# A change to a kernel

A Trainium2 kernel in Tile. Each change is traced through the code before it is run; then its result is given, and at the end why.

## The inputs

From the reference program:

~~~python
D_MODEL = 1024
BATCH = 1
SEQ = 512
DEPTH = 2
CHUNK = 64
QBLK = 128
POOL_WIDTH = D_MODEL
POOL_GROUPS = 4
POOL_GROUP = POOL_WIDTH // POOL_GROUPS
POOL_WINDOWS = (2, 4, 8, 16)
DIFF_QK_DIM = 128
DIFF_V_DIM = 2 * DIFF_QK_DIM
DIFF_HEADS = D_MODEL // DIFF_V_DIM
DIFF_QK_WIDTH = DIFF_HEADS * 2 * DIFF_QK_DIM
DIFF_V_WIDTH = DIFF_HEADS * DIFF_V_DIM
ROT_DIM = DIFF_QK_DIM // 4
ROPE_THETA = 500000.0
N_BRANCHES = 2
IN_WIDTH = POOL_WIDTH + 2 * DIFF_QK_WIDTH + DIFF_V_WIDTH + N_BRANCHES * D_MODEL
FFN_HIDDEN = -(-8 * D_MODEL // (3 * 256)) * 256
NORM_EPS = 1e-6
HEAD_DIM = 64
BRANCH_WIDTH = D_MODEL
N_BRANCH = 3
SSM_INNER = BRANCH_WIDTH
SSM_HEAD_DIM = 64
SSM_HEADS = SSM_INNER // SSM_HEAD_DIM
SSM_GROUPS = 4
SSM_HEADS_PER_GROUP = SSM_HEADS // SSM_GROUPS
SSM_STATE = 128
SSM_CONV_DIM = SSM_INNER + 2 * SSM_GROUPS * SSM_STATE
CONV_WIDTH = 4
SSD_CHUNK = 128
SWA_HEADS = BRANCH_WIDTH // HEAD_DIM
SWA_KV_HEADS = 4
SWA_GROUP = SWA_HEADS // SWA_KV_HEADS
def setup_inputs(seed=0):
    out = dict(first_inputs(seed))
    for name, value in second_inputs(seed + 1).items():
        if name != "x":
            out[name + "_2"] = value
    return out
def setup_inputs(seed=0):
    import zlib
    import numpy as np
    out = dict(_drawn_inputs(seed))
    spreads = {}
    factors = {'q_norm_g': 5.807,
     'k_norm_g': 5.933,
     'lam_k2': 4.165,
     'subln_g': 4.354,
     'pool_scale': 4.314,
     'norm2_g': 2.721,
     'conv_b_2': 41.787,
     'sinks_2': 64.0,
     'gate_bias_2': 15.19,
     'norm_w_2': 3.75,
     'd_skip_2': 64.0,
     'ssm_norm_w_2': 5.798,
     'f_bias_2': 64.0}
    for name, (base, spread) in spreads.items():
        noise = np.random.default_rng([zlib.crc32(name.encode()), seed]).standard_normal(out[name].shape)
        drawn = base * np.exp(spread * noise) if base else spread * noise
        out[name] = __import__('jax').numpy.asarray(drawn.astype(out[name].dtype))
    for name, factor in factors.items():
        out[name] = (out[name] * factor).astype(out[name].dtype)
    return out
~~~

## The kernel

This version passes the check below. Parts that the changes do not touch are left out, as marked.

~~~python
import math
from contextlib import ExitStack
import numpy as np
import concourse.bass as bass
import concourse.tile as tile
from concourse import mybir
F32 = mybir.dt.float32
F32R = mybir.dt.float32r
BF16 = mybir.dt.bfloat16
AF = mybir.ActivationFunctionType
ALU = mybir.AluOpType
AX = mybir.AxisListType.X
P = 128
S = 512
D = 1024
KT = D // P
TT = S // P
WK = 2
NG = 6
NA = 4
NT = 2
NSA = 3
EPS = 1e-6
NEG = -1e30
HID = 2816
FFN_GROUPS = ((0, 8), (8, 8), (16, 6))
def const_arrays():
    f = np.float32
    ar = np.arange(P)
    tok = (np.arange(TT)[None, :] * P + ar[:, None]).astype(f)
    def tables(theta, rot):
        inv = (f(theta) ** (-np.arange(0, rot, 2, dtype=f) / f(rot))).astype(f)
        ang = (tok[:, :, None] * inv[None, None, :]).astype(f)
        return np.cos(ang).astype(f), np.sin(ang).astype(f)
    c1, s1 = tables(500000.0, 32)
    c2, s2 = (np.tile(t.transpose(2, 1, 0).reshape(32, S), (4, 1)) for t in tables(10000.0, 64))
    chunk = np.where((ar[:, None] < 64) & (ar[None, :] >= 64), NEG, 0.0)
    causal = np.where(ar[None, :] > ar[:, None], NEG, 0.0)
    prev = np.where(ar[None, :] > ar[:, None], 0.0, NEG)
    oneh = np.zeros((P, 16))
    for h in range(16):
        oneh[h, h] = -8.0
        oneh[32 + h, h] = -8.0
    parts = [
        ("ident", np.eye(P)),
        ("triones", np.concatenate([(ar[:, None] <= ar[None, :]) * 1.0, np.ones((P, S - P))], 1)),
        ("strict", (ar[:, None] > ar[None, :]) * 1.0),
        ("chunk", np.concatenate([np.zeros((P, S - P)), chunk], 1)),
        ("band", np.concatenate([prev, causal], 1)),
        ("inv", np.broadcast_to(1.0 / (np.arange(16) + 1.0), (P, 16))),
        ("oneh", oneh),
        ("c1", c1.reshape(P, -1)),
        ("s1", s1.reshape(P, -1)),
        ("c2", c2),
        ("s2", s2),
    ]
    return {n: np.ascontiguousarray(a, dtype=f) for n, a in parts}
def offsets(parts):
    off, o = {}, 0
    for n, w in parts:
        off[n] = (o, w)
        o += w
    return off, o
CONST_COLS = [("ident", P), ("triones", S), ("oneh", 16), ("band", 2 * P),
              ("strict", P), ("c1", 64), ("s1", 64), ("inv", 16), ("chunk", S),
              ("c2", S), ("s2", S)]
CONST_OFF, CONST_N = offsets(CONST_COLS)
CONST_KEEP = CONST_OFF["strict"][0]
CONST_BLK1 = CONST_OFF["c1"][0]
CONST_SWA = CONST_OFF["c2"][0]
COL_COLS = [("n1", 16), ("n2", 16), ("nw", 16), ("fin", 8), ("pscale", 16), ("cw", 128), ("cb", 32),
            ("gb", 48), ("qg", 2), ("kg", 2), ("sub", 4), ("ssm", 16), ("lam", 8)]
COL_OFF, COL_N = offsets(COL_COLS)
ROW_COLS = [("qg", 64), ("kg", 64), ("dtf", 64), ("alog", 32), ("dskip", 32), ("sinks", 32)]
ROW_OFF, ROW_N = offsets(ROW_COLS)
def col_arrays(a):
    def cols(v):
        return v.reshape(-1, P).T
    qg, kg = a["q_norm_g"], a["k_norm_g"]
    one = np.ones((2, 32), np.float32)
    parts = {
        "n1": cols(a["norm1_g"]), "n2": cols(a["norm2_g"]), "nw": cols(a["norm_w_2"]),
        "fin": cols(a["final_norm_w_2"]), "pscale": cols(a["pool_scale"]),
        "cw": cols(a["conv_w_2"]), "cb": cols(a["conv_b_2"]), "gb": cols(a["gate_bias_2"]),
        "qg": np.concatenate([one, qg[:, 32:]], 1).T, "kg": np.concatenate([one, kg[:, 32:]], 1).T,
        "sub": cols(a["subln_g"]), "ssm": cols(a["ssm_norm_w_2"]),
# ... lines 87 to 89 left out
def row_arrays(a):
    parts = {
        "qg": a["q_norm_g"][:, :32], "kg": a["k_norm_g"][:, :32],
        "dtf": np.concatenate([a["dt_bias_2"], a["f_bias_2"]], 1),
        "alog": a["a_log_2"], "dskip": a["d_skip_2"], "sinks": a["sinks_2"],
    }
    row = np.concatenate([parts[n].reshape(-1) for n, _ in ROW_COLS])
    return np.ascontiguousarray(np.broadcast_to(row, (P, ROW_N)))
SZ = (2048, 1024, 16, 1024, 256, 256, 1024, 1024, 1024, 1024, 16, 1024, 3072)
XBC, ZA, DT, BQ, BK, BV, BZ, CQ, CK, CV, CF, CZ, GT = (int(v) for v in np.cumsum((0,) + SZ)[:-1])
# ... lines 100 to 113 left out
W_TOTAL = 2 * (1024 * 6144 + 4 * 256 * 256 + 1024 * 1024 + 1024 * 5632 + 2816 * 1024
               + 1024 * (12832 + 96) + 3 * 1024 * 1024 + 1024 * 1024)
class Kernel:
    def __init__(self, tc, x, wts, consts, colsd, rowsd, out):
        self.tc, self.nc = tc, tc.nc
        self.x_d, self.w_d, self.c_d, self.col_d, self.row_d, self.out_d = x, wts, consts, colsd, rowsd, out
        self.plan, self.woff = [], 0
    def tt(self, out, a, b, op, eng=None):
        (eng or self.nc.vector).tensor_tensor(out, a, b, op=op)
    def mul(self, out, a, b, eng=None):
        self.tt(out, a, b, ALU.mult, eng)
    def add(self, out, a, b, eng=None):
        self.tt(out, a, b, ALU.add, eng)
    def sub(self, out, a, b, eng=None):
        self.tt(out, a, b, ALU.subtract, eng)
    def ts(self, out, a, s1, op0, s2=None, op1=None, eng=None):
        e = eng or self.nc.vector
        if s2 is None:
            e.tensor_scalar(out, a, s1, None, op0=op0)
        else:
            e.tensor_scalar(out, a, s1, s2, op0=op0, op1=op1)
    def stt(self, out, a, s, b, op0, op1):
        self.nc.vector.scalar_tensor_tensor(out, a, s, b, op0=op0, op1=op1)
    def masked(self, out, nm, sc, mask, scale, init=3e38):
        self.nc.vector.tensor_tensor_reduce(out=out, in0=sc, in1=mask, scale=-scale, scalar=init,
                                            op0=ALU.add, op1=ALU.min, accum_out=nm)
    def act(self, out, a, f, **kw):
        self.nc.scalar.activation(out, a, f, **kw)
    def mm(self, out, l, r, start, stop):
        self.nc.tensor.matmul(out, l, r, start=start, stop=stop)
    def mm3(self, out, l, r, start, stop):
        self.mm(out, l[0], r[0], start, False)
        self.mm(out, l[0], r[1], False, False)
        self.mm(out, l[1], r[0], False, stop)
    def pair(self, pool, shape, tag, bufs=1):
        return [pool.tile(shape, F32R, tag=tag + n, name=tag + n, bufs=bufs) for n in "HL"]
    def split_v(self, pool, pss, n, tag):
        v = self.pair(pool, [P, TT, n], "v")
        for i, ps in enumerate(pss):
            t = pool.tile([P, 2, n], F32, tag=tag, name="vt")
            self.mul(t, ps, self.rc[:, 2 * i:2 * i + 2].unsqueeze(2).to_broadcast([P, 2, n]))
            self.split_to(*(x[:, 2 * i:2 * i + 2] for x in v), t)
        return v
    def tr(self, out, a):
        self.nc.tensor.transpose(out, a, self.ident)
    def rpow(self, out, a):
        n = a.shape[-1]
        self.tt(out, a, self.mhalf[:, :n], ALU.pow, self.nc.gpsimd)
    def col(self, name, i):
        o, _ = COL_OFF[name]
        return self.cols[:, o + i:o + i + 1]
    def row(self, name, i, n):
        o, _ = ROW_OFF[name]
        return self.rows[:, o + i * n:o + (i + 1) * n]
    def cst(self, name):
        o, n = CONST_OFF[name]
        if o >= CONST_BLK1:
            return self.consts1[:, o - CONST_BLK1:o - CONST_BLK1 + n]
        return self.consts[:, o:o + n]
    def split(self, src, scale=None):
        H = self.act_p.tile([P, S], F32R, tag="act", name="aH")
        L = self.act_p.tile([P, S], F32R, tag="act", name="aL")
        self.split_to(H, L, src, scale)
        return H, L
    def split_to(self, H, L, src, scale=None):
        if scale is None:
            self.act(H, src, AF.Copy)
            self.sub(L, src, H.bitcast(F32))
        else:
            self.act(H, src, AF.Copy, scale=scale)
            self.stt(L, src, scale, H.bitcast(F32), ALU.mult, ALU.subtract)
    def wload(self, name, idx, rows, nr, ranges, width):
# ... lines 186 to 189 left out
        raw = self.wr_p.tile([P, WK, 256], F32, tag="wr", name="wr")
        H = self.wh_p.tile([P, WK, 256], F32R, tag="wH", name="wH")
        L = self.wl_p.tile([P, WK, 256], F32R, tag="wL", name="wL")
# ... lines 193 to 197 left out
    def halves(self, name, idx, r0, nk, ranges, width=256):
        k0 = 0
        while k0 < nk:
            n = min(WK, nk - k0)
            if callable(r0):
                rows = [seg for k in range(k0, k0 + n) for seg in r0(k)]
            else:
                rows = [(r0 + k0 * P, n * P)]
            yield k0, n, self.wload(name, idx, rows, n, ranges, width)
            k0 += n
    def proj_b(self, name, idx, ranges, acts, width=256, r0=0, late=0):
        nk = len(acts)
        w = list(self.halves(name, idx, r0, nk, ranges, width))
        out = [self.ps_mm.tile([P, S], F32, tag="mm", name="mmb") for _ in range(width // P)]
        for lo, hi in ((0, nk - late), (nk - late, nk)):
            for j, ps in enumerate(out):
                sl = slice(j * P, (j + 1) * P)
                for k0, n, (H, L) in w:
# ... lines 216 to 223 left out
    def proj_a(self, name, idx, ranges, acts):
        nk = len(acts)
        w = self.early or list(self.halves(name, idx, 0, nk, ranges))
        self.early = None
        out = []
        for i in range(2):
            ps = self.ps_mm.tile([P, 2, 256], F32, tag="mm", name="mma")
# ... lines 231 to 236 left out
                        self.mm(ps[:, t], xH[:, sl], H[:, k, :], kk == 0 and t == 0, False)
                        self.mm(ps[:, t], xL[:, sl], H[:, k, :], False, False)
                        self.mm(ps[:, t], xH[:, sl], L[:, k, :], False, kk == nk - 1 and t == 1)
            out.append(ps)
        return out
    def begin_norm(self, gname, layer, quick=False):
        self.quick = quick
        self.norm = (gname, layer)
        self.xg = []
        self.acc = self.nrm_p.tile([P, S], F32, tag="acc", name="acc")
    def finish_x(self, k, x, need_split=True, store=False):
        gname, layer = self.norm
        if store:
            self.nc.sync.dma_start(self.xs_d[k], x)
        if need_split:
            self.xg.append(self.split(x, self.col(gname, layer * KT + k)))
        if k == 0:
            self.act(self.acc, x, AF.Square)
        else:
            sq = self.nrm_p.tile([P, S], F32, tag="sq", name="sq")
            self.act(sq, x, AF.Square)
            self.add(self.acc, self.acc, sq, None if self.quick else self.nc.gpsimd)
        if k == KT - 1:
            self.finish_norm()
    def finish_norm(self):
        ps = self.ps_tp.tile([P, S], F32, tag="tp", name="ssq")
        for t in range(TT):
            self.mm(ps[:, t:t + 1], self.acc[:, t * P:(t + 1) * P], self.ones[:, :1], True, True)
        ms = self.nrm_p.tile([P, TT], F32, tag="ms", name="ms")
        self.ts(ms, ps[:, :TT], 1.0 / D, ALU.mult, EPS, ALU.add)
        self.rc = self.nrm_p.tile([P, TT], F32, tag="rc", name="rc", bufs=2)
        self.rpow(self.rc, ms)
        self.rh = self.nrm_p.tile([P, TT], F32, tag="rh", name="rh", bufs=2)
        self.ts(self.rh, self.rc, 0.5, ALU.mult)
        dg = self.nrm_p.tile([P, TT, P], F32, tag="sq", name="dg")
        self.mul(dg, self.ident.unsqueeze(1).to_broadcast([P, TT, P]),
                 self.rc.unsqueeze(2).to_broadcast([P, TT, P]))
        pb = self.ps_tp.tile([P, S], F32, tag="tp", name="rB_ps")
        self.mm(pb, self.ones, dg.rearrange("p t c -> p (t c)"), True, True)
        self.rB = self.nrm_p.tile([P, S], F32, tag="rB", name="rB", bufs=2)
        self.act(self.rB, pb, AF.Copy)
    def setup(self, ctx):
        tc, nc = self.tc, self.nc
        pool = lambda n, b, **kw: ctx.enter_context(tc.tile_pool(name=n, bufs=b, **kw))
        cp = pool("const", 1)
        self.cp = cp
        self.act_p = pool("actp", 33)
        self.wr_p, self.wh_p, self.wl_p = pool("wrp", 3), pool("whp", 6), pool("wlp", 6)
        self.nrm_p = pool("nrm", 1)
        self.ps_mm = pool("psmm", 3, space=bass.MemoryType.PSUM)
        self.ps_sc = pool("pssc", 2, space=bass.MemoryType.PSUM)
        self.ps_tp = pool("pstp", 3, space=bass.MemoryType.PSUM)
        self.xs_d = nc.dram_tensor("x_mid", (KT, P, S), F32, kind="Internal").ap()
        self.cols = cp.tile([P, COL_N], F32, name="cols")
        n1 = COL_OFF["n1"][1]
        nc.sync.dma_start(self.cols[:, :n1], self.col_d[:, :n1])
        self.ones = cp.tile([P, P], F32, name="ones")
        nc.vector.memset(self.ones, 1.0)
        self.act(self.ones, self.ones, AF.Copy)
    def setup2(self, wp):
        tc, nc, cp = self.tc, self.nc, self.cp
        n1 = COL_OFF["n1"][1]
        nc.sync.dma_start(self.cols[:, n1:], self.col_d[:, n1:])
        o, n = COL_OFF["pscale"]
        self.ts(self.cols[:, o:o + n], self.cols[:, o:o + n], 0.5, ALU.mult)
        self.consts1 = wp.tile([P, CONST_SWA - CONST_BLK1], F32, name="consts1")
        nc.sync.dma_start(self.consts1, self.c_d[:, CONST_BLK1:CONST_SWA])
        self.consts = cp.tile([P, CONST_KEEP], F32, name="consts")
        nc.sync.dma_start(self.consts, self.c_d[:, :CONST_KEEP])
        self.rows = cp.tile([P, ROW_N], F32, name="rows")
        nc.sync.dma_start(self.rows, self.row_d)
        self.ident = self.cst("ident")
        self.mhalf = cp.tile([P, 16], F32, name="mhalf")
        nc.vector.memset(self.mhalf, -0.5)
        self.identb = cp.tile([P, P], BF16, name="identb")
        nc.vector.tensor_copy(self.identb, self.ident)
        self.causal = cp.tile([P, P], BF16, name="causal")
        self.strict = cp.tile([P, P], F32R, name="strictr")
        self.oneh = cp.tile([64, 16], F32R, name="onehr")
        strict = self.wr_p.tile([P, WK, 256], F32, tag="wr", name="strict")[:, 0, :P]
        nc.sync.dma_start(strict, self.c_d[:, CONST_KEEP:CONST_BLK1])
        nc.vector.tensor_copy(self.causal, self.cst("band")[:, P:])
        nc.scalar.activation(self.strict, strict, AF.Copy)
        nc.scalar.activation(self.oneh, self.cst("oneh")[:64], AF.Copy)
        o, n = COL_OFF["cw"]
        n2 = n + COL_OFF["cb"][1] + COL_OFF["gb"][1]
        self.ts(self.cols[:, o:o + n2], self.cols[:, o:o + n2], 0.5, ALU.mult)
        for l in range(2):
            o = COL_OFF["sub"][0] + 2 * l
            lam_init = 0.8 - 0.6 * math.exp(-0.3 * l)
            self.ts(self.cols[:, o:o + 2], self.cols[:, o:o + 2], 0.5 * (1.0 - lam_init), ALU.mult)
    def layer1(self, l, wp):
        nc = self.nc
        self.wp = wp
        lam_init = 0.8 - 0.6 * math.exp(-0.3 * l)
        lo = COL_OFF["lam"][0] + 4 * l
        pr = wp.tile([P, 2], F32, tag="lpr", name="lpr")
        self.mul(pr, self.cols[:, lo:lo + 4:2], self.cols[:, lo + 1:lo + 4:2])
        pl = self.ps_tp.tile([P, S], F32, tag="tp", name="lam_ps")
        self.mm(pl[:, :2], self.ones, pr, True, True)
        el = wp.tile([P, 2], F32, tag="lel", name="lel")
        self.act(el, pl[:, :2], AF.Exp)
        self.nlam = wp.tile([P, 1], F32, tag="nlam", name="nlam")
        self.ts(self.nlam, el[:, 1:2], el[:, 0:1], ALU.subtract, -lam_init, ALU.add)
        self.rot = {}
        for q in ("qg", "kg"):
            g = self.row(q, l, 32)
            A = wp.tile([P, TT, 2, 16], F32, tag="rA" + q, name="rA")
            B = wp.tile([P, TT, 2, 16], F32, tag="rB" + q, name="rBt")
# ... lines 346 to 355 left out
        r2 = wp.tile([P, TT], F32, tag="r2", name="r2")
# ... lines 357 to 368 left out
        for c in range(4):
            for j, ps in enumerate(self.proj_b("w_out", l, [(c * 256, 256)], xg_m, r0=rows)):
                n = 2 * c + j
                self.add(self.xT[:, n], ps, self.xT[:, n])
# ... lines 373 to 375 left out
        for gi, (h0, nh) in enumerate(FFN_GROUPS):
            last = gi == len(FFN_GROUPS) - 1
            hid = []
            for i in range(nh):
                c = (h0 + i) * P
                pg, pu = self.proj_b("w_ffn_in", l, [(c, P), (HID + c, P)], hn)
                t = wp.tile([P, S], F32, tag="g", name="ff_t", bufs=2)
                u = wp.tile([P, S], F32, tag="p0", name="ff_u", bufs=2)
                th = wp.tile([P, S], F32, tag="p1", name="ff_th", bufs=2)
# ... lines 385 to 390 left out
            if last:
                self.begin_norm(*(("n1", 1) if l == 0 else ("nw", 0)))
            for c in range(4):
                for j, ps in enumerate(self.proj_b("w_ffn_out", l, [(c * 256, 256)], hid, r0=h0 * P)):
                    n = 2 * c + j
                    self.add(self.xT[:, n], ps, self.xT[:, n])
                    if last:
                        self.finish_x(n, self.xT[:, n], store=l == 1)
    def qk1(self, l, h, which):
        wp, nc = self.wp, self.nc
        base = 1024 if which == "qg" else 2048
        ps = self.proj_a("w_in", l, [(base + h * 256, 256)], self.xg)
        ss = wp.tile([P, TT, 2], F32, tag="qss", name="qss", bufs=2)
        for i in range(2):
            sq = wp.tile([P, 4, P], F32, tag="qsq", name="qsq")
# ... lines 406 to 408 left out
        rq = wp.tile([P, TT, 2], F32, tag="rq", name="rq", bufs=2)
# ... lines 410 to 413 left out
        qn = wp.tile([P, TT, 2, P], F32, tag="qn", name="qn")
# ... lines 415 to 419 left out
        A, B = self.rot[which]
        m = wp.tile([P, TT, 2, 32], F32, tag="rm", name="rm")
        n = wp.tile([P, TT, 2, 32], F32, tag="rn", name="rn")
# ... lines 423 to 428 left out
        for c in range(2):
            pt = self.ps_tp.tile([P, S], F32, tag="tp", name="qT_ps")
# ... lines 431 to 436 left out
    def attn1(self, l, h):
        wp, nc = self.wp, self.nc
        q = self.qk1(l, h, "qg")
        k = self.qk1(l, h, "kg")
        ps = self.proj_a("w_in", l, [(3072 + h * 256, 256)], self.xg)
        v = self.split_v(wp, ps, 256, "qsq")
        scale = 128 ** -0.5
        on = wp.tile([P, TT, 256], F32, tag="on", name="on")
        for i in range(TT):
            N = (i + 1) * P
            mx = wp.tile([P, 2], F32, tag="mx", name="mx", bufs=3)
            sm = wp.tile([P, 2], F32, tag="sm", name="sm", bufs=3)
            pt = []
            for c in range(2):
                sc = self.ps_sc.tile([P, S], F32, tag="sc", name="sc")
                self.mm3(sc[:, :N], [t[:, i * P:N] for t in q[c]], [t[:, :N] for t in k[c]], True, True)
                p = wp.tile([P, S], F32, tag=f"p{c}", name="p", bufs=2)
                self.masked(p[:, :N], mx[:, c:c + 1], sc[:, :N], self.cst("chunk")[:, S - N:], scale)
                self.act(p[:, :N], p[:, :N], AF.Exp, bias=mx[:, c:c + 1], scale=-1.0, accum_out=sm[:, c:c + 1])
                pt.append(p)
# ... lines 457 to 460 left out
            tp = self.ps_tp.tile([P, S], F32, tag="tp", name="aT_ps")
# ... lines 462 to 465 left out
            av = self.ps_tp.tile([P, S], F32, tag="tp", name="av")
            for j in range(i + 1):
                self.mm3(av[:, :256], [t[:, j * P:(j + 1) * P] for t in aT], [t[:, j] for t in v], j == 0, j == i)
            ss = wp.tile([P, 2], F32, tag="oss", name="oss", bufs=2)
            jk = wp.tile([P, 256], F32, tag="ojk", name="ojk")
# ... lines 471 to 475 left out
        for j in range(2):
            tp = self.ps_tp.tile([P, S], F32, tag="tp", name="oT_ps")
            for t in range(TT):
                self.tr(tp[:, t * P:(t + 1) * P], on[:, t, j * P:(j + 1) * P])
            T = wp.tile([P, S], F32, tag=f"Ts{j}", name="Ts", bufs=2)
            self.act(T, tp, AF.Copy, scale=self.col("sub", 2 * l + j))
            Ts.append(T)
        return Ts
    def merge1(self, l, h, Ts):
        wp, nc = self.wp, self.nc
        rB = self.rB
        w = 2 << h
        pooled = []
        for j, ps in enumerate(self.proj_b("w_in", l, [(h * 256, 256)], self.xg)):
            u = wp.tile([P, 16 + S], F32, tag="u", name="u", bufs=2)
            nc.gpsimd.memset(u[:, :16], 0.0)
            self.mul(u[:, 16:], ps, rB)
            src = u
            sh = 1
            while sh < w:
                o = wp.tile([P, 16 + S], F32, tag="ws", name="ws", bufs=2)
                lo = 2 * sh - 1
                self.add(o[:, lo:], src[:, lo:], src[:, lo - sh:16 + S - sh], nc.gpsimd)
                src = o
                sh *= 2
            pl = wp.tile([P, S], F32, tag="g", name="pl", bufs=2)
            self.stt(pl, src[:, 16:], 1.0 / w, u[:, 16:], ALU.mult, ALU.subtract)
            self.mul(src[:, 16:16 + w], src[:, 16:16 + w], self.cst("inv")[:, :w], nc.gpsimd)
            self.sub(pl[:, :w], src[:, 16:16 + w], u[:, 16:16 + w], nc.gpsimd)
            pooled.append(self.split(pl))
        Ps = []
        for j, ps in enumerate(self.proj_b("pool_w", (l, h), [(0, 256)], pooled)):
            o = wp.tile([P, S], F32, tag=f"Ps{j}", name="Ps")
            self.act(o, ps, AF.Copy, scale=self.col("pscale", l * KT + 2 * h + j))
            Ps.append(o)
        merged = []
        for base, dst in ((4096, Ps), (5120, Ts)):
            for j, ps in enumerate(self.proj_b("w_in", l, [(base + h * 256, 256)], self.xg)):
                g = wp.tile([P, S], F32, tag="g", name="g", bufs=2)
                self.mul(g, ps, rB)
                self.act(g, g, AF.Tanh, scale=0.5)
                self.stt(dst[j], g, 1.0, dst[j], ALU.add, ALU.mult)
        for j in range(2):
            self.add(Ps[j], Ps[j], Ts[j], nc.gpsimd)
            merged.append(self.split(Ps[j]))
        return merged
    def layer2(self, l, bp):
        tc = self.tc
        self.mg = bp.tile([P, KT, S], F32, tag="mg", name="mg")
        with tc.tile_pool(name=f"br0_{l}", bufs=1) as wp:
            self.wp = wp
            y = self.branch_ssm(l, bp)
        with tc.tile_pool(name=f"gate_{l}", bufs=NG) as gp:
            self.mix(l, 0, y, gp)
            for i, branch in ((1, self.branch_swa), (2, self.branch_fox)):
                with tc.tile_pool(name=f"br{i}_{l}", bufs=1) as wp:
                    self.wp = wp
                    y = branch(l, bp)
                self.mix(l, i, y, gp)
            return self.out2(l, gp)
    def mix(self, l, i, y, gp):
        gate = {}
        ahead = NG // 2
        for c in range(4 + ahead):
            if c < 4:
                gate[c] = ([gp.tile([P, S], F32, tag="G", name="G") for _ in range(2)] if i else
                           [self.mg[:, 2 * c], self.mg[:, 2 * c + 1]])
                self.gates(l, i, c, gate[c])
            if c >= ahead:
                self.project(l, i, c - ahead, y, gate[c - ahead])
    def out2(self, l, gp):
        merged = []
        for n in range(KT):
            merged.append(self.split(self.mg[:, n], 0.5))
        self.begin_norm(*(("nw", 1) if l == 0 else ("fin", 0)), quick=l == 1)
        xs = []
        for c in range(4):
            for j, ps in enumerate(self.proj_b("w_out_2", l, [(c * 256, 256)], merged)):
                n = 2 * c + j
                if l == 0:
                    x = gp.tile([P, S], F32, tag="G", name="x")
                else:
                    x = self.act_p.tile([P, S], F32, tag="act", name="x")
                self.nc.sync.dma_start(x, self.xs_d[n])
                xs.append(x)
                self.add(x, ps, x)
                self.finish_x(n, x, need_split=l == 0, store=l == 0)
        return xs
    def branch_ssm(self, l, bp):
        self.steps2(l, bp)
        return [t for g in range(4) for t in self.mamba(l, g)]
    def branch_swa(self, l, bp):
        self.nsink = self.wp.tile([P, 32], F32, tag="nsink", name="nsink")
        o, n = ROW_OFF["sinks"]
        self.ts(self.nsink, self.rows[:, o:o + n], -1.0, ALU.mult)
        self.rope_tables()
        self.swa_kv(l)
        return [t for pr in range(2) for t in self.swa(l, pr)]
    def branch_fox(self, l, bp):
        self.fox_cum(l)
        return [t for g in range(4) for t in self.fox(l, g)]
    def gates(self, l, i, c, dst):
        for j, ps in enumerate(self.proj_b("w_in_2", l, [(GT + i * D + c * 256, 256)], self.xg)):
            self.mul(dst[j], ps, self.rB)
            self.act(dst[j], dst[j], AF.Tanh, scale=0.5, bias=self.col("gb", (l * 3 + i) * KT + 2 * c + j))
    def project(self, l, i, c, y, gate):
        r0 = 0
        if i == 1:
            r0 = lambda k: [((k // 4 * 8 + k % 4) * 64, 64), ((k // 4 * 8 + 4 + k % 4) * 64, 64)]
        for j, ps in enumerate(self.proj_b("w_proj_2", (l, i), [(c * 256, 256)], y, r0=r0)):
            n = 2 * c + j
            self.stt(gate[j], gate[j], 1.0, ps, ALU.add, ALU.mult)
            if i:
                self.add(self.mg[:, n], self.mg[:, n], gate[j], self.nc.gpsimd)
    def steps2(self, l, bp):
        wp, nc = self.wp, self.nc
        ps, = self.proj_b("w_in_2", l, [(DT, 16), (CF, 16)], self.xg, width=P)
        raw = wp.tile([P, S], F32, tag="xs", name="raw", bufs=2)[:32]
        self.mul(raw, ps[:32], self.rB[:32])
        tp = self.ps_tp.tile([P, S], F32, tag="tp", name="dt_ps")
        for t in range(TT):
            nc.tensor.transpose(tp[:, t * 32:(t + 1) * 32], raw[:, t * P:(t + 1) * P], self.ident[:32, :32])
        x = wp.tile([P, TT, 32], F32, tag="dtx", name="dtx")
        self.add(x, tp[:, :128].rearrange("p (t h) -> p t h", t=TT),
                 self.row("dtf", l, 32).unsqueeze(1).to_broadcast([P, TT, 32]))
        u = wp.tile([P, TT, 32], F32, tag="dtu", name="dtu")
        z = wp.tile([P, TT, 32], F32, tag="dtz", name="dtz")
        w = wp.tile([P, TT, 32], F32, tag="dtw", name="dtw")
# ... lines 604 to 613 left out
        dt = wp.tile([P, TT, 16], F32, tag="dt", name="dt")
        self.ts(dt, x[:, :, :16], 0.0, ALU.max)
        self.stt(dt, u[:, :, :16], 2.0, dt, ALU.mult, ALU.add)
        lf = bp.tile([P, TT, 64], F32, tag="lf", name="lf")
# ... lines 618 to 621 left out
        a = wp.tile([P, 16], F32, tag="sa", name="sa")
        self.act(a, self.row("alog", l, 16), AF.Exp)
        ad = wp.tile([P, TT, 16], F32, tag="ad", name="ad")
        self.stt(ad, dt, -1.0, a.unsqueeze(1).to_broadcast([P, TT, 16]), ALU.mult, ALU.mult)
        aH = wp.tile([P, TT, 16], F32R, tag="aH", name="adH")
        aL = wp.tile([P, TT, 16], F32R, tag="aL", name="adL")
        self.split_to(aH, aL, ad)
        tp = self.ps_tp.tile([P, S], F32, tag="tp", name="ecum_ps")
# ... lines 630 to 632 left out
        ec = wp.tile([P, 2, TT, 16], F32, tag="ec", name="ec")
        self.act(ec.rearrange("p u t h -> p (u t h)"), tp[:, :128], AF.Exp)
        self.dt, self.aH, self.aL, self.ecum, self.dec, self.lf = dt, aH, aL, ec[:, 0], ec[:, 1], lf
    def conv(self, l, ps, ti, out):
        wp, nc = self.wp, self.nc
        u = wp.tile([P, 4 + S], F32, tag="cu", name="cu", bufs=2)
        nc.gpsimd.memset(u[:, :4], 0.0)
        self.mul(u[:, 4:], ps, self.rB)
        a = wp.tile([P, S], F32, tag="ca", name="ca", bufs=2)
        cw = lambda j: self.col("cw", (l * 4 + j) * 16 + ti)
        self.act(a, u[:, 4:], AF.Identity, scale=cw(3), bias=self.col("cb", l * 16 + ti))
        for j in range(3):
            self.stt(a, u[:, 1 + j:1 + j + S], cw(j), a, ALU.mult, ALU.add)
        self.act(out, a, AF.Tanh)
        self.stt(out, out, 1.0, a, ALU.add, ALU.mult)
    def mamba(self, l, g):
        wp, nc = self.wp, self.nc
# ... lines 650 to 652 left out
        xdt = wp.tile([P, TT, 256], F32, tag="xdt", name="xdt", bufs=2)
        y = wp.tile([P, TT, 256], F32, tag="y", name="y", bufs=2)
        pss = self.proj_b("w_in_2", l, [(XBC + g * 256, 256)], self.xg)
        dsk = self.row("dskip", l, 16)
        for j, ps in enumerate(pss):
            xs = wp.tile([P, S], F32, tag="xs", name="xs", bufs=2)
            self.conv(l, ps, 2 * g + j, xs)
            tp = self.ps_tp.tile([P, S], F32, tag="tp", name="xs_ps")
# ... lines 661 to 670 left out
        bmT = wp.tile([P, S], F32, tag="bmT", name="bmT", bufs=2)
        cmT = wp.tile([P, S], F32, tag="cmT", name="cmT", bufs=2)
        self.conv(l, pss[0], 8 + g, bmT)
        self.conv(l, pss[1], 12 + g, cmT)
        tp = self.ps_tp.tile([P, S], F32, tag="tp", name="bm_ps")
        for t in range(TT):
            self.tr(tp[:, t * P:(t + 1) * P], bmT[:, t * P:(t + 1) * P])
        bm = wp.tile([P, TT, P], F32, tag="bm", name="bm", bufs=2)
        self.act(bm.rearrange("p t n -> p (t n)"), tp, AF.Copy)
        z = wp.tile([P, TT, 256], F32, tag="z", name="z", bufs=2)
        for i, ps in enumerate(self.proj_a("w_in_2", l, [(ZA + g * 256, 256)], self.xg)):
            for t in range(2):
                self.act(z[:, 2 * i + t], ps[:, t], AF.Tanh, scale=self.rh[:, 2 * i + t:2 * i + t + 1])
# ... lines 684 to 686 left out
        ss = wp.tile([P, TT, 2], F32, tag="gss", name="gss", bufs=2)
        prev = None
        for c in range(TT):
            cs = slice(c * P, (c + 1) * P)
            Ms = []
            for nm, src in (("MH", self.aH), ("ML", self.aL)):
                M = wp.tile([P, 4, P], F32R, tag=nm, name=nm)
                self.mul(M, tri4, src[:, c, h0:h0 + 4].bitcast(F32).unsqueeze(2).to_broadcast([P, 4, P]), nc.gpsimd)
                Ms.append(M)
            seg = self.ps_sc.tile([P, S], F32, tag="sc", name="seg")
            for i, M in enumerate(Ms):
                self.mm(seg, self.strict, M.rearrange("p h l -> p (h l)"), i == 0, i == 1)
            E = wp.tile([P, 4, P], F32, tag="E", name="E", bufs=2)
            self.act(E.rearrange("p h l -> p (h l)"), seg, AF.Exp)
            cb = self.ps_tp.tile([P, S], F32, tag="tp", name="cb")
            self.mm(cb[:, :P], bmT[:, cs], cmT[:, cs], True, True)
            cbm = wp.tile([P, P], F32, tag="cbm", name="cbm", bufs=2)
            self.mul(cbm, cb[:, :P], tri)
            G = wp.tile([P, 4, P], F32, tag="G", name="G", bufs=2)
            self.mul(G, E, cbm.unsqueeze(1).to_broadcast([P, 4, P]))
            yp = self.ps_sc.tile([P, S], F32, tag="sc", name="yp")
            for h in range(4):
                self.mm(yp[:, h * 64:(h + 1) * 64], G[:, h], xdt[:, c, h * 64:(h + 1) * 64], True, True)
            if c:
                self.mm(yp[:, 256:], cmT[:, cs], prev, True, True)
                yo = wp.tile([P, 256], F32, tag="yo", name="yo", bufs=2)
# ... lines 713 to 715 left out
            if c < TT - 1:
                xw = wp.tile([P, 256], F32, tag="xw", name="xw")
                self.mul(xw.rearrange("p (h d) -> p h d", h=4), xdt[:, c].rearrange("p (h d) -> p h d", h=4),
                         E[:, :, P - 1:P].to_broadcast([P, 4, 64]), nc.gpsimd)
                st = self.ps_tp.tile([P, S], F32, tag="tp", name="st")
                self.mm(st[:, :256], bm[:, c], xw, True, True)
                new = wp.tile([P, 256], F32, tag="prev", name="prev", bufs=2)
                if c:
                    self.mul(new.rearrange("p (h d) -> p h d", h=4), prev.rearrange("p (h d) -> p h d", h=4),
                             b4(self.dec[:, c, h0:h0 + 4]), nc.gpsimd)
                    self.add(new, st[:, :256], new)
                else:
                    self.act(new, st[:, :256], AF.Copy)
                prev = new
            self.add(y[:, c], yp[:, :256], y[:, c])
            self.stt(y[:, c], y[:, c], self.rh[:, c:c + 1], z[:, c], ALU.mult, ALU.mult)
            jk = wp.tile([P, 256], F32, tag="yo", name="jk", bufs=2)
# ... lines 733 to 737 left out
        for j in range(2):
            tp = self.ps_tp.tile([P, S], F32, tag="tp", name="yT_ps")
# ... lines 740 to 743 left out
    def rope_tables(self):
        self.rope = []
        for n in ("c2", "s2"):
            t = self.wp.tile([P, S], F32, tag="r" + n, name="r" + n)
            o, w = CONST_OFF[n]
            self.nc.sync.dma_start(t, self.c_d[:, o:o + w])
            self.mul(t, t, self.rB, self.nc.gpsimd)
            self.rope.append(t)
    def rope_split(self, pss):
        wp = self.wp
        c, s = self.rope
        out = []
        for a, b, op in ((0, 1, ALU.subtract), (1, 0, ALU.add)):
            m = wp.tile([P, S], F32, tag="m", name="m")
            n = wp.tile([P, S], F32, tag="n", name="n")
# ... lines 759 to 765 left out
    def gather(self, dst, row, parts, part, h):
        for k in range(2):
            self.nc.sync.dma_start(dst[row + 32 * k:row + 32 * k + 32].bitcast(F32),
                                   parts[k][part][32 * h:32 * h + 32].bitcast(F32))
    def swa_kv(self, l):
        wp = self.wp
        cols = [(BK + kv * 64 + 32 * k, 32) for k in range(2) for kv in range(4)]
        r = self.rope_split(self.proj_b("w_in_2", l, cols, self.xg))
        self.kH = [wp.tile([P, S], F32R, tag=f"kH{i}", name="kH") for i in range(4)]
        self.kL = [wp.tile([P, S], F32R, tag=f"kL{i}", name="kL") for i in range(2)]
# ... lines 776 to 779 left out
        self.v = wp.tile([P, TT, 256], F32, tag="v", name="v")
        for i, ps in enumerate(self.proj_a("w_in_2", l, [(BV, 256)], self.xg)):
            self.mul(self.v[:, 2 * i:2 * i + 2], ps,
                     self.rc[:, 2 * i:2 * i + 2].unsqueeze(2).to_broadcast([P, 2, 256]))
    def swa(self, l, pr):
        wp, nc = self.wp, self.nc
        out = []
        for jp in range(2):
# ... lines 788 to 791 left out
            A = [wp.tile([P, 2, S], F32R, tag="A", name="A", bufs=NSA) for _ in range(2)]
# ... lines 793 to 796 left out
            zr = [(BZ + (h + j) * 64, 64) for j in range(2) for h in (ha, hb)]
            for j, ps in enumerate(self.proj_b("w_in_2", l, zr, self.xg)):
                ws.append(self.silu_b(ps, j, "n"))
            ts_ = [wp.tile([P, S], F32, tag=f"t{j}", name="t") for j in range(2)]
            for i in range(TT):
                N = P if i == 0 else 256
# ... lines 803 to 805 left out
                for kv in range(2):
                    h0 = 8 * pr + 4 * kv + 2 * jp
                    sc = self.ps_sc.tile([P, 2, 256], F32, tag="sc", name="sc")
                    for j in range(2):
                        lq = A[kv][:, j, i * P:(i + 1) * P]
                        hs = slice(64 * kv, 64 * kv + 64)
                        o = sc[:, j, :N]
                        self.mm(o, lq, self.kH[2 * pr + kv][:, k0:k0 + N], j == 0, False)
                        self.mm(o, lq[hs], self.kL[pr][hs, k0:k0 + N], False, j == 1)
                    st = wp.tile([P, 3, 2], F32, tag="st", name="st", bufs=4)
                    nm, es, sm = (st[:, k] for k in range(3))
                    sk = self.row("sinks", l, 16)[:, h0:h0 + 2]
                    p = wp.tile([P, 2, 256], F32, tag="p", name="p", bufs=3)
                    for j in range(2):
                        h = l * 16 + h0 + j
                        self.masked(p[:, j, :N], nm[:, j:j + 1], sc[:, j, :N], self.cst("band")[:, 2 * P - N:], 0.125,
                                    self.nsink[:, h:h + 1])
                        self.act(p[:, j, :N], p[:, j, :N], AF.Exp, scale=-1.0,
# ... lines 824 to 830 left out
                    tp = self.ps_tp.tile([P, 2, 2, P], F32, tag="tp", name="pT_ps")
# ... lines 832 to 834 left out
                    t = wp.tile([P, 2, 2, P], F32, tag="pT", name="pT", bufs=2)
                    self.act(t[:, :nb], tp[:, :nb], AF.Copy)
                    pT.append(t)
                av = self.ps_tp.tile([P, 2, P], F32, tag="tp", name="av")
# ... lines 839 to 848 left out
    def silu_b(self, ps, j, tag="th"):
        wp = self.wp
        zr = wp.tile([P, S], F32, tag=f"w{j}", name="zr", bufs=2)
        th = wp.tile([P, S], F32, tag=tag, name="th")
        self.mul(zr, ps, self.rB)
        self.act(th, zr, AF.Tanh, scale=0.5)
        self.stt(zr, th, 1.0, zr, ALU.add, ALU.mult)
        return zr
    def fox_cum(self, l):
        wp, nc = self.wp, self.nc
        ps = self.ps_tp.tile([64, S], F32, tag="tp", name="cum_ps")
        tri = self.cst("triones")
        for t in range(TT):
            self.mm(ps[:, t * P:], self.lf[:, t], tri[:, :S - t * P], t == 0, t == TT - 1)
        hl = wp.tile([64, S], F32R, tag="cumHL", name="cumHL")
        tmp = wp.tile([64, S], F32R, tag="th", name="cumH")
        self.act(tmp, ps, AF.Copy)
        self.act(hl[:32], ps[:32], AF.Copy)
        self.sub(hl[32:], ps[32:], tmp[32:].bitcast(F32))
        self.cum = hl
    def fox_qk(self, l, c):
        wp, nc = self.wp, self.nc
        A, B1 = [], []
        for which, ps in zip("qk", self.proj_b("w_in_2", l, [(CQ + c, P), (CK + c, P)], self.xg)):
            t = wp.tile([P, S], F32, tag="t", name="qk")
            tH = wp.tile([P, S], F32R, tag="tH", name="qkH")
            if which == "q":
                tL = wp.tile([P, S], F32R, tag="tL", name="qL")
            else:
                tL = wp.tile([P, S], F32R, tag="B2", name="kL", bufs=2)
            self.mul(t, ps, self.rB)
            self.split_to(tH, tL, t)
            for h in range(2):
                hs = slice(64 * h, 64 * h + 64)
                os = slice(64 - 64 * h, 128 - 64 * h)
                tag, other, dst = ("A", tL, A) if which == "q" else ("B1", tH, B1)
                d = wp.tile([P, S], F32R, tag=tag, name=tag, bufs=NA)
                nc.sync.dma_start(d[hs].bitcast(F32), tH[hs].bitcast(F32))
                nc.sync.dma_start(d[os].bitcast(F32), other[hs].bitcast(F32))
                dst.append(d)
        return A, B1, tL
    def fox(self, l, g):
        wp, nc = self.wp, self.nc
        c0 = g * 256
        v = wp.tile([P, TT, 256], F32, tag="v", name="v")
        for i, ps in enumerate(self.proj_a("w_in_2", l, [(CV + c0, 256)], self.xg)):
            self.mul(v[:, 2 * i:2 * i + 2], ps,
                     self.rc[:, 2 * i:2 * i + 2].unsqueeze(2).to_broadcast([P, 2, 256]))
        ws = [self.silu_b(ps, j) for j, ps in enumerate(self.proj_b("w_in_2", l, [(CZ + c0, 256)], self.xg))]
        out = []
        for j in range(2):
            A, B1, kL = self.fox_qk(l, c0 + j * P)
            CB = []
            for h in range(2):
                hd = 4 * g + 2 * j + h
                cb = self.ps_tp.tile([P, S], F32, tag="tp", name="cumB_ps")
                self.mm(cb, self.oneh[:, hd:hd + 1].to_broadcast([64, P]), self.cum, True, True)
                CB.append(wp.tile([P, S], F32, tag="CB", name="CB", bufs=2))
                self.act(CB[h], cb, AF.Copy)
            y = wp.tile([P, S], F32, tag=f"y{j}", name="y")
            for i in range(TT):
                N = (i + 1) * P
                pTs = []
                for h in range(2):
                    sc = self.ps_sc.tile([P, S], F32, tag="sc", name="sc")
                    lq = A[h][:, i * P:N]
                    self.mm(sc[:, :N], lq, B1[h][:, :N], True, False)
                    hs = slice(64 * h, 64 * h + 64)
                    self.mm(sc[:, :N], A[h][hs, i * P:N], kL[hs, :N], False, False)
                    self.mm(sc[:, i * P:N], self.identb, self.causal, False, True)
                    st = wp.tile([P, 3], F32, tag="st", name="st", bufs=4)
                    p = wp.tile([P, S], F32, tag="p", name="p", bufs=3)
                    self.masked(p[:, :N], st[:, 0:1], sc[:, :N], CB[h][:, :N], 0.125)
                    self.act(p[:, :N], p[:, :N], AF.Exp, bias=st[:, 0:1], scale=-1.0, accum_out=st[:, 1:2])
                    nc.vector.reciprocal(st[:, 2:3], st[:, 1:2])
                    self.ts(p[:, :N], p[:, :N], st[:, 2:3], ALU.mult)
                    tp = self.ps_tp.tile([P, S], F32, tag="tp", name="pT_ps")
                    for b in range(i + 1):
                        self.tr(tp[:, b * P:(b + 1) * P], p[:, b * P:(b + 1) * P])
                    pT = wp.tile([P, S], F32, tag="pT", name="pT", bufs=NT)
                    self.act(pT[:, :N], tp[:, :N], AF.Copy)
                    pTs.append(pT)
                av = self.ps_tp.tile([P, P], F32, tag="tp", name="av")
                for b in range(i + 1):
                    for h in range(2):
                        hh = 2 * j + h
                        self.mm(av[64 * h:64 * h + 64], v[:, b, hh * 64:(hh + 1) * 64],
                                pTs[h][:, b * P:(b + 1) * P], b == 0, b == i)
                o = slice(i * P, N)
                self.stt(y[:, o], av, 0.5, ws[j][:, o], ALU.mult, ALU.mult)
            out.append(self.split(y))
        return out
def body(tc, x, wts, consts, colsd, rowsd, out, stop=None):
    k = Kernel(tc, x, wts, consts, colsd, rowsd, out)
    with ExitStack() as ctx:
        k.setup(ctx)
        with tc.tile_pool(name="blk1", bufs=1) as wp:
            k.xT = wp.tile([P, KT, S], F32, name="xT")
            k.begin_norm("n1", 0, quick=True)
            first = k.halves("w_in", 0, 0, KT, [(1024 + 3 * 256, 256)])
            k.early = []
            for i in range(KT):
                tc.nc.sync.dma_start(k.xT[:, i], x[:, i])
                if i in (0, 2, 4):
                    k.early.append(next(first))
            k.setup2(wp)
            for i in range(KT):
                k.finish_x(i, k.xT[:, i])
                if i == 1:
                    k.early.append(next(first))
            for l in range(2):
                k.layer1(l, wp)
                if stop == l + 1:
                    for i in range(KT):
                        tc.nc.sync.dma_start(out[:, i], k.xT[:, i])
                    return k
        with tc.tile_pool(name="blk2", bufs=1) as bp:
            for l in range(2):
                xs = k.layer2(l, bp)
                if stop == l + 3:
                    for i in range(KT):
                        tc.nc.sync.dma_start(out[:, i], k.xs_d[i] if l == 0 else xs[i])
                    return k
            for i in range(KT):
                k.stt(xs[i], xs[i], k.col("fin", i), k.rB, ALU.mult, ALU.mult)
                tc.nc.sync.dma_start(out[:, i], xs[i])
    return k
def arrays_of(inputs):
    a = {n: np.asarray(v, dtype=np.float32) for n, v in inputs.items()}
    c = const_arrays()
    x = np.ascontiguousarray(a["x"][0].T.reshape(KT, P, S).transpose(1, 0, 2))
    cst = np.ascontiguousarray(np.concatenate([c[n] for n, _ in CONST_COLS], 1))
    return a, {"xt": x, "consts": cst, "cols": col_arrays(a), "rows": row_arrays(a)}
def kernel(**inputs):
    import concourse.bacc as _bacc
    from concourse.bass_utils import run_bass_kernel_spmd as _run
    a, arrays = arrays_of(inputs)
    nc = _bacc.Bacc("TRN2", target_bir_lowering=False, num_devices=1)
    dram = {n: nc.dram_tensor(n, v.shape, F32, kind="ExternalInput").ap() for n, v in arrays.items()}
    wts = nc.dram_tensor("wts", (W_TOTAL,), F32, kind="ExternalInput").ap()
    out = nc.dram_tensor("out", (P, KT, S), F32, kind="ExternalOutput").ap()
    with tile.TileContext(nc, schedule_with_timeline_sim=True) as tc:
        k = body(tc, dram["xt"], wts, dram["consts"], dram["cols"], dram["rows"], out)
    arrays["wts"] = pack_weights(k.plan, a, W_TOTAL)
    r = _run(nc, [arrays], core_ids=[0])
    y = np.asarray(r.results[0]["out"])
    return np.ascontiguousarray(y.transpose(1, 0, 2).reshape(D, S).T)[None]
~~~

## The check

Each version is built for the chip and then run in the instruction-level simulator with its race detector on. The run must end, and the outputs must be finite and agree with the reference within bounds. A version can fail by a data race, a semaphore race, a deadlock, NaN or inf, wrong values, a read of memory that it has not written, or a refusal by the build. The simulator fills memory that was never written with NaN and refuses most reads of bytes that still belong to an earlier tile. Tile gives a tile its slot at its first write; tiles of one tag take their slots in the order in which the code first writes them, while other ready work may be reordered; a deadlock over slots is found when the kernel is built.

## Change 1, to the kernel above

~~~diff
--- before.py
+++ after.py
@@ -19,6 +19,8 @@
 NG = 6
 NA = 4
 NT = 2
+PS1 = (4, 2, 2)
+PS2 = ((3, 2, 3),(3, 2, 3),(2, 3, 3))
 NSA = 3
 EPS = 1e-6
 NEG = -1e30
@@ -283,9 +285,6 @@
         self.act_p = pool("actp", 33)
         self.wr_p, self.wh_p, self.wl_p = pool("wrp", 3), pool("whp", 6), pool("wlp", 6)
         self.nrm_p = pool("nrm", 1)
-        self.ps_mm = pool("psmm", 3, space=bass.MemoryType.PSUM)
-        self.ps_sc = pool("pssc", 2, space=bass.MemoryType.PSUM)
-        self.ps_tp = pool("pstp", 3, space=bass.MemoryType.PSUM)
         self.xs_d = nc.dram_tensor("x_mid", (KT, P, S), F32, kind="Internal").ap()
         self.cols = cp.tile([P, COL_N], F32, name="cols")
         n1 = COL_OFF["n1"][1]
@@ -293,6 +292,9 @@
         self.ones = cp.tile([P, P], F32, name="ones")
         nc.vector.memset(self.ones, 1.0)
         self.act(self.ones, self.ones, AF.Copy)
+    def psum(self, ctx, mm, sc, tp):
+        self.ps_mm, self.ps_sc, self.ps_tp = (
+            ctx.enter_context(self.tc.tile_pool(name="ps", bufs=n, space=bass.MemoryType.PSUM)) for n in (mm, sc, tp))
     def setup2(self, wp):
         tc, nc, cp = self.tc, self.nc, self.cp
         n1 = COL_OFF["n1"][1]
@@ -522,17 +524,18 @@
     def layer2(self, l, bp):
         tc = self.tc
         self.mg = bp.tile([P, KT, S], F32, tag="mg", name="mg")
-        with tc.tile_pool(name=f"br0_{l}", bufs=1) as wp:
-            self.wp = wp
-            y = self.branch_ssm(l, bp)
-        with tc.tile_pool(name=f"gate_{l}", bufs=NG) as gp:
-            self.mix(l, 0, y, gp)
-            for i, branch in ((1, self.branch_swa), (2, self.branch_fox)):
-                with tc.tile_pool(name=f"br{i}_{l}", bufs=1) as wp:
-                    self.wp = wp
-                    y = branch(l, bp)
-                self.mix(l, i, y, gp)
-            return self.out2(l, gp)
+        with ExitStack() as gc:
+            for i, branch in enumerate((self.branch_ssm, self.branch_swa, self.branch_fox)):
+                with ExitStack() as pc:
+                    self.psum(pc, *PS2[i])
+                    if i == 1:
+                        gp = gc.enter_context(tc.tile_pool(name=f"gate_{l}", bufs=NG))
+                    with tc.tile_pool(name=f"br{i}_{l}", bufs=1) as wp:
+                        self.wp = wp
+                        y = branch(l, bp)
+                    self.mix(l, i, y, gp if i else None)
+                    if i == 2:
+                        return self.out2(l, gp)
     def mix(self, l, i, y, gp):
         gate = {}
         ahead = NG // 2
@@ -942,7 +945,8 @@
     k = Kernel(tc, x, wts, consts, colsd, rowsd, out)
     with ExitStack() as ctx:
         k.setup(ctx)
-        with tc.tile_pool(name="blk1", bufs=1) as wp:
+        with tc.tile_pool(name="blk1", bufs=1) as wp, ExitStack() as pc:
+            k.psum(pc, *PS1)
             k.xT = wp.tile([P, KT, S], F32, name="xT")
             k.begin_norm("n1", 0, quick=True)
             first = k.halves("w_in", 0, 0, KT, [(1024 + 3 * 256, 256)])
~~~

### Trace

1. The diff, hunk by hunk.
- Constants: `PS1 = (4, 2, 2)`, and `PS2` with (3,2,3) for branch 0, (3,2,3) for branch 1 and (2,3,3) for branch 2. The order is mm, sc, tp.
- `setup`: the three kernel-long PSUM pools (mm 3, sc 2, tp 3) go.
- New `psum(ctx, mm, sc, tp)`: opens three pools, all named "ps", and binds `self.ps_mm`, `self.ps_sc`, `self.ps_tp`.
- `layer2`: one loop over the branches. Each opens its PSUM pools in `pc`; `gate_{l}` opens at i == 1 in `gc`; `mix` gets `gp if i else None`; `out2` returns from within i == 2.
- `body`: blk1 opens `PS1` in an `ExitStack` beside `wp`.

2. Bank totals. PSUM has 8 banks of 2 KiB per partition. Every tile here is [P, 512] fp32 or smaller, hence one padded bank. PS1 is 4+2+2 = 8, and the PS2 rows are 3+2+3 = 8, 3+2+3 = 8 and 2+3+3 = 8. Each set closes before the next opens: `pc` ends with each branch, and the blk1 stack ends with blk1. The space fits.

3. Are the three attributes bound before use? `setup` has no matmul; its only activation is on `self.ones`, in SBUF. In `body`, `k.psum(pc, *PS1)` precedes the first `finish_x`, and `finish_norm` is the first printed user of `ps_tp`. In `layer2`, `self.psum(pc, *PS2[i])` precedes `branch(l, bp)`. The generator in `psum` is unpacked into three targets in the order mm, sc, tp. The final loop in `body` uses only `xs`, `cols` and `rB`, all SBUF. This closes.

4. Do any PSUM tiles cross a pool's closing? `proj_a` and `proj_b` results are consumed by the caller's printed loops into SBUF (`self.mul(dst[j], ps, self.rB)`, `self.stt(gate[j], ...)`). What branches return are `self.split(...)` tiles in `act_p`, or, for `mamba` and `swa`, lists whose last lines are left out. `out2` runs `finish_norm` while `pc` of i == 2 is open. No printed PSUM tile is read after its pool closes. Whether three pools may share the name "ps" is not shown by the code, so no verdict rests on it.

5. `gp` for i == 0. In `mix`, the tile list is taken only `if i`; otherwise gate[c] is `[self.mg[:, 2 * c], self.mg[:, 2 * c + 1]]`. `None` is never called. SBUF pools still nest: br0 closes before `gate_{l}` opens, and br1 and br2 open and close inside it. This closes.

6. blk1 with tp = 2 rather than 3. `finish_norm`: `ssq` is read by `self.ts(ms, ps...)`, and `rB_ps` is written only after `dg`, which depends on that read. `attn1` has `aT_ps`, then `av`; the matmuls of `av` need `aT`, made from `aT_ps` in left-out lines. `oT_ps` comes one at a time. No printed place needs three at once. mm = 4 only adds a slot.

7. Branch 2 body with mm = 2, sc = 3, tp = 3. In `fox`, `proj_a` makes two mm tiles, copied into `v`; the next `proj_b` makes two, read by `silu_b`; `fox_qk` makes two, read by `self.mul(t, ps, self.rB)`. Within these printed calls each pair is consumed by operations that do not wait for another mm tile. Two slots are enough there.

8. `mix` at i = 2, still with mm = 2. `ahead = NG // 2` = 3, and the gate pool has NG = 6 slots of tag "G".
- c = 0, 1, 2: `gates` fills two G tiles each. After c = 2 all 6 slots hold gate[0], gate[1], gate[2]. No `project` has been issued.
- c = 3: the code calls `self.gates(l, i, c, gate[c])` first, then `self.project(l, i, c - ahead, ...)`, that is project(0).
The question is whether gates(3) can finish before project(0) has run.

9. Slot by slot at c = 3. `proj_b` inside gates(3) creates two mm tiles, a0 and a1, first written before project(0)'s tiles b0 and b1 in code order. With two slots, a0 and a1 take both. They are released by `self.mul(dst[j], ps, self.rB)`. For j = 0 that is the first write of the seventh G tile of this mix, so it needs a free G slot.
A G slot frees only when gate[0][0] or gate[0][1] is finished with. Their last uses are in project(0): `self.stt(gate[j], gate[j], 1.0, ps, ALU.add, ALU.mult)` and `self.add(self.mg[:, n], self.mg[:, n], gate[j], self.nc.gpsimd)`. That `stt` reads b0, and b0 needs an mm slot. Both are held by a0 and a1.
The cycle: a0 waits for G, G waits for project(0), project(0) waits for b0, b0 waits for a0 or a1.

10. Can reordering break it? Tiles of one tag are first written in code order, so b0 cannot take an mm slot before a0 and a1. G tiles of c = 1 and c = 2 are read by project(1) and project(2), which come later still, so no other G slot frees. G tiles of the i = 1 mix are already released and merely make the six slots available.

11. Does the same reasoning wrongly condemn the passing code? With mm = 3, a0 and a1 take two slots and b0 the third. The `stt` on b0 and the `add` free gate[0][0] and b0's slot; gates(3) then writes its first G tile, and b1 gets a slot. So it runs, as it does here at i = 1 with mm = 3. At i = 0 the gates land in `mg`, so no G slot is waited for. The third mm slot was what the lookahead rested on, and PS2[2] removes it.

12. Remaining place: `out2` at mm = 2. Each pair is read by `self.add(x, ps, x)`; x at l = 0 is a G tile written by a DMA and released after `finish_x`. No second mm pair is needed there, but control does not get this far.

13. Forecast. The PSUM banks fit, bindings precede use, and the moved pools nest. The single fault met is the slot cycle in the third mix of layer 0 at c = 3, between the two mm slots and the six G slots. It does not depend on the schedule, because code order fixes the first writes in both tags. The build should report it as a deadlock over slots.

Verdict before the run: it deadlocks (chance of passing: 3 in 100).

### Result

The version deadlocked.

~~~text
DeadlockException: Deadlock detected!
Tile G_22735 (needed by I-22811, InstTensorTensor from kernel.py::124) is waiting for a slot of tag 'G' (without tag= or offset=, a tile's tag is its name) of pool 'gate_0' (bufs=6); all of that tag's slots are held by G_22495, G_22496, G_22575, G_22576, G_22655, G_22656.
Tile mmb_22839 (needed by I-22841, InstMatmult from kernel.py::145) is waiting for a slot of tag 'mm' of pool 'ps' (bufs=2); all of that tag's slots are held by mmb_22761, mmb_22762.
Tile wH_22906 (needed by I-22909, InstActivation from kernel.py::143) is waiting for a slot of tag 'wH' (without tag= or offset=, a tile's tag is its name) of pool 'whp' (bufs=6); all of that tag's slots are held by wH_22816, wH_22822, wH_22828, wH_22834, wH_22894, wH_22900.
Tile wr_22977 (needed by I-22980, InstDMACopy from kernel.py::196) is waiting for a slot of tag 'wr' (without tag= or offset=, a tile's tag is its name) of pool 'wrp' (bufs=3); all of that tag's slots are held by wr_22905, wr_22911, wr_22971.
If the tiles on a line above must be live at the same time, raise bufs= for their tag or give some of them another tag.
  line 994, in kernel: with tile.TileContext(nc, schedule_with_timeline_sim=True) as tc:
~~~

## Trying a fix

Step 9 found it: `G_22735` needs a slot of `gate_0` (bufs=6), `mmb_22839` needs one of `ps` (bufs=2), held by `mmb_22761` and `mmb_22762`. The repair must issue project(0) before gates(3); shortening `ahead` does so and keeps `PS2`.

~~~diff
--- before.py
+++ after.py
@@ -539,5 +539,5 @@
     def mix(self, l, i, y, gp):
         gate = {}
-        ahead = NG // 2
+        ahead = NG // 2 - 1
         for c in range(4 + ahead):
             if c < 4:
~~~

With `ahead` = 2 the order is gates 0, 1, 2, project(0), gates(3), then the rest. The first three gates fill exactly six G slots, and project(0) frees two without waiting for gates(3). `range(4 + ahead)` still reaches project(3), and no tile or byte is added. The scheduler had passed blk1 and the first fox branch. Left are `out2` and layer 1 with two mm slots, whose pairs drain without a later pair, and handovers between PSUM pools. Chance of passing: 90 in 100.

The patched version passed the check.

The pass confirms that the slot cycle is gone with `PS2` unchanged; the patched version was not run on a chip. The patch cures the fault. "The repair must issue project(0) before gates(3)" is false: by the code, a third `mm` slot in `PS2[2]` would also break the cycle. Given up is the issue of gates(3) before project(0), in the first two mixes too, where the trace found no cycle; `ahead` could be shortened for `i == 2` alone, which no run tested.

## Why change 1 failed

The deciding rule is given with the check: slots go at first write, and within a tag first writes keep code order. So `gates` at c = 3 has first claim on the `mm` slots although `project` at c = 3 must free its G slots. The same order stood in `mix` before the change, protected by the three slots of `psmm`: project(0) could take the third.

On a chip. The build stops while the instructions are being ordered, so no program exists and nothing reaches a chip.

The trace in hindsight. The forecast was right. Step 9 decided it, on step 8's count of six G slots, and the message shows the waits of both tags. Step 11 rightly names the third slot that saved the earlier kernel.

Step 12 is false in "control does not get this far": Tile schedules on leaving the context, and the error comes from `with tile.TileContext`, so `out2` had already been traced; only its ordering was not reached. The patched version passed with `out2` at two `mm` slots, as the step expected of the pairs.

The doubt in step 4 is settled: the builder accepted pools all named "ps" and went on to scheduling. Steps 4, 6 and 7 rest partly on left-out lines of `mamba`, `swa`, `attn1` and `proj_a`; the cycle needs none of them.

To carry over. When a change cuts a PSUM tag's slots, walk every lookahead loop that uses it at the trip where its SBUF tag is full. Check that the consumer which frees the SBUF slot can still get a PSUM slot while the producer's results hold theirs.
